# A change to a kernel

A Trainium2 kernel in Tile. Each change is traced through the code before it is run; then its result is given, and at the end why.

## The inputs

From the reference program:

~~~python
D_MODEL = 1024
BATCH = 1
SEQ = 1024
DEPTH = 1
DEC_BATCH = 1
DEC_SEQ = 512
PAST_LEN = 128
D_RNN = D_MODEL
RG_BLOCKS = 16
RG_BW = D_RNN // RG_BLOCKS
RG_C = 8.0
CONV_W = 4
CONV_LEFT = 2
HEAD_DIM = 64
HEADS_PER_GROUP = 8
ATT_GROUPS = ((128, 1), (512, 4), (2048, 16))
N_GROUPS = len(ATT_GROUPS)
ATT_W = N_GROUPS * HEADS_PER_GROUP * HEAD_DIM
ATT_OUT = HEADS_PER_GROUP * HEAD_DIM
ATT_BLOCK = 64
ROT_DIM = HEAD_DIM // 4
ROPE_THETA = 500000.0
D_FF = ((-(-8 * D_MODEL // 3) + 255) // 256) * 256
N_MOD = 6
EPS = 1e-6
NEG_INF = -1e30
IN_SPLITS = (D_RNN, 2 * D_RNN, 2 * D_RNN + ATT_W, 2 * D_RNN + 2 * ATT_W, 2 * D_RNN + 3 * ATT_W)
IN_COLS = 2 * D_RNN + 3 * ATT_W + 2 * D_MODEL
kernel_name = 'griffin_dilated_window_adaln_encoder'
_drawn_inputs = setup_inputs
def setup_inputs(seed: int = 0) -> dict:
    key = jax.random.key(seed)
    ks = jax.random.split(key, 24)
    def nrm(k, shape, s):
        return jax.random.normal(k, shape, jnp.float32) * s
    a0 = jax.random.uniform(ks[15], (DEPTH, 2, D_RNN), jnp.float32, minval=0.9, maxval=0.999)
    return {
        'x_prompt': nrm(ks[0], (BATCH, SEQ, D_MODEL), 1.0),
        'x_sample': nrm(ks[1], (DEC_BATCH, DEC_SEQ, D_MODEL), 1.0),
        'c_prompt': nrm(ks[2], (BATCH, D_MODEL), 1.0),
        'c_sample': nrm(ks[3], (DEC_BATCH, D_MODEL), 1.0),
        'w_ada': nrm(ks[4], (DEPTH, D_MODEL, N_MOD * D_MODEL), 0.5 * D_MODEL ** -0.5),
        'b_ada': nrm(ks[5], (DEPTH, N_MOD * D_MODEL), 0.01),
        'norm1_g': 1.0 + nrm(ks[6], (DEPTH, D_MODEL), 0.02),
        'w_in': nrm(ks[7], (DEPTH, D_MODEL, IN_COLS), D_MODEL ** -0.5),
        'conv_w': nrm(ks[8], (DEPTH, CONV_W, D_RNN), CONV_W ** -0.5),
        'conv_b': nrm(ks[9], (DEPTH, D_RNN), 0.01),
        'rg_wa': nrm(ks[10], (DEPTH, 2, RG_BLOCKS, RG_BW, RG_BW), RG_BW ** -0.5),
        'rg_ba': nrm(ks[11], (DEPTH, 2, RG_BLOCKS, RG_BW), 0.01),
        'rg_wx': nrm(ks[12], (DEPTH, 2, RG_BLOCKS, RG_BW, RG_BW), RG_BW ** -0.5),
        'rg_bx': nrm(ks[13], (DEPTH, 2, RG_BLOCKS, RG_BW), 0.01),
        'rg_lambda': jnp.log(a0) - jnp.log1p(-a0),
        'w_br_rnn': nrm(ks[16], (DEPTH, D_RNN, D_MODEL), D_RNN ** -0.5),
        'w_br_attn': nrm(ks[17], (DEPTH, ATT_OUT, D_MODEL), ATT_OUT ** -0.5),
        'w_out': nrm(ks[18], (DEPTH, D_MODEL, D_MODEL), D_MODEL ** -0.5),
        'norm2_g': 1.0 + nrm(ks[19], (DEPTH, D_MODEL), 0.02),
        'w_ffn_in': nrm(ks[20], (DEPTH, D_MODEL, 2 * D_FF), D_MODEL ** -0.5),
        'w_ffn_out': nrm(ks[21], (DEPTH, D_FF, D_MODEL), D_FF ** -0.5),
        'final_g': 1.0 + nrm(ks[22], (D_MODEL,), 0.02),
    }
def setup_inputs(seed=0):
    import zlib
    import numpy as np
    out = dict(_drawn_inputs(seed))
    spreads = {}
    factors = {'b_ada': 4.696,
     'norm1_g': 8.0,
     'conv_b': 8.0,
     'rg_ba': 41.61,
     'rg_bx': 37.085,
     'norm2_g': 8.0,
     'final_g': 8.057}
    for name, (base, spread) in spreads.items():
        noise = np.random.default_rng([zlib.crc32(name.encode()), seed]).standard_normal(out[name].shape)
        drawn = base * np.exp(spread * noise) if base else spread * noise
        out[name] = __import__('jax').numpy.asarray(drawn.astype(out[name].dtype))
    for name, factor in factors.items():
        out[name] = (out[name] * factor).astype(out[name].dtype)
    return out
~~~

## The kernel

This version passes the check below. Parts that the changes do not touch are left out, as marked.

~~~python
from collections import deque
from contextlib import ExitStack
import numpy as np
import concourse.bass as bass
import concourse.tile as tile
from concourse import mybir
from concourse._compat import with_exitstack
F32 = mybir.dt.float32
F32R = mybir.dt.float32r
BF16 = mybir.dt.bfloat16
AF = mybir.ActivationFunctionType
ALU = mybir.AluOpType
PSUM = bass.MemoryType.PSUM
P = 128
D = 1024
KD = 8
SEQS = ((0, 1024), (1024, 512))
T = 1536
NCH = 3
CH = 512
NT = 12
NFF = 22
HT = 384
EPS = 1e-6
DILS = (1, 4, 16)
BIG = 1e30
FILL, NR, NA = (2, 5), 3, 3
# ... lines 28 to 59 stand in the diff
    x, cT, c, w_ada1, w_ada2, b_ada1, vecs, final_g, w_in, w_bra, w_brb, w_out, w_fi, w_fo, gw,
    rope, mask, ident, y_prompt, y_sample, dbg=None, manual=True,
):
    nc = tc.nc
    v, s, g_, pe, sp = nc.vector, nc.scalar, nc.gpsimd, nc.tensor, nc.sync
    def dram(name, shape):
        if dbg is not None and name in dbg:
# ... lines 67 to 73 stand in the diff
    x1d = dram("x1d", [T, D])
    ffd = dram("ffd", [NFF, P, T])
    h2d = dram("h2d", [2, KD, P, HT])
    hsd = dram("hsd", [7, P, 4, HT])
    gtd = dram("gtd", [2, 2, D])
    if manual:
        ctx.enter_context(tc.manual_schedule())
    const = ctx.enter_context(tc.tile_pool(name="const", bufs=1))
    act1 = ctx.enter_context(tc.tile_pool(name="act1", bufs=6))
    wts = ctx.enter_context(tc.tile_pool(name="wts", bufs=2))
    tmp = ctx.enter_context(tc.tile_pool(name="tmp", bufs=2))
    psm = ctx.enter_context(tc.tile_pool(name="psm", bufs=4, space=PSUM))
    pss = ctx.enter_context(tc.tile_pool(name="pss", bufs=4, space=PSUM))
    def mmb():
        return psm.tile([P, CH], F32, tag="mm", name="mm")
    def sdb():
        return pss.tile([P, CH], F32, tag="sd", name="sd")
    idt = const.tile([P, P], F32, name="idt")
    vec = const.tile([P, 144], F32, name="vec")
    AB = const.tile([P, 4, 2, KD], F32, name="AB")
    mod = const.tile([P, 4, 2, KD], F32, name="mod")
    st = const.tile([P, 64], F32, name="st")
    side = deque()
    debt = [0.0]
    def drive(gen, rate=1.0):
        for _ in gen:
            debt[0] += rate
            while debt[0] >= 1.0:
                debt[0] -= 1.0
                if side:
                    side.popleft()()
    def drain():
        while side:
            side.popleft()()
    class Stream:
        def __init__(self, srcs, pool=wts, shape=(P, KD, P), raw="raw", hi="hi", lo="lo", rb=None):
            self.srcs, self.pool, self.shape = srcs, pool, list(shape)
# ... lines 111 to 119 left out
        def split(self, n, eng=v):
            self.load(n)
            while self.ns < min(n, len(self.srcs)):
                t = self.raws.pop(self.ns)
# ... lines 124 to 128 left out
        def get(self, i):
            self.load(i + 1)
            self.split(i + 1)
            return self.parts.pop(i)
# ... lines 133 to 136 left out
    def split(t, hi, lo, eng=v):
        s.copy(out=hi, in_=t)
        eng.tensor_tensor(out=lo, in0=t, in1=hi.bitcast(F32), op=ALU.subtract)
    def mm3(ps, w, xs, nk, k0=0, first=True, last=True):
        hi, lo = w
        xh, xl = xs
        for k in range(k0, nk):
            a = first and k == 0
            z = last and k == nk - 1
# ... lines 146 to 148 left out
    def rstd(dst, ss, n):
        a = st[:, 32:32 + n]
        b = st[:, 40:40 + n]
        v.tensor_scalar(out=a, in0=ss, scalar1=1.0 / D, scalar2=EPS, op0=ALU.mult, op1=ALU.add)
# ... lines 153 to 156 left out
        v.tensor_scalar(out=b, in0=b, scalar1=-0.5, scalar2=1.5, op0=ALU.mult, op1=ALU.add)
        v.tensor_tensor(out=dst, in0=dst, in1=b, op=ALU.mult)
    sp.dma_start(out=vec, in_=vecs)
    sp.dma_start(out=idt, in_=ident)
    h = []
    WORDER = (0, 3, 1, 4, 2, 5, 6, 7, 8, 9, 10, 11)
    mgs = list(range(52, 68))
    zorder = [mgs.pop(0), mgs.pop(0)]
    for j in range(KD):
        zorder += [j, 8 + j]
        if j in FILL:
            zorder.append(mgs.pop(0))
# ... lines 169 to 175 left out
    p0 = p0s.enter_context(tc.tile_pool(reuse_waits="tile", name="p0", bufs=1))
# ... lines 177 to 181 left out
    v.tensor_copy(out=sel, in_=idt[:2, :2].unsqueeze(2).to_broadcast([2, 2, P]))
# ... lines 183 to 193 left out
    def loadx(t):
        a = p0.tile([P, D], F32, tag="x", bufs=8, name="xt")
        sp.dma_start(out=a, in_=x[t * P:(t + 1) * P, :])
        xt.append(a)
    def norm_sq(t):
        jk = p0.tile([P, D], BF16, tag="jk", name="jk")
        s.activation(out=jk, in_=xt[t], func=AF.Square, accum_out=st[:, t:t + 1])
# ... lines 201 to 232 left out
    def ada_bias(hf, q):
        kr = slice(4 * hf, 4 * hf + 4)
        v.tensor_tensor(out=AB[:, 1, q, kr], in0=AB[:, 1, q, kr], in1=vec[:, 104 + 4 * hf:108 + 4 * hf], op=ALU.add)
    def ada_done(hf):
        kr = slice(4 * hf, 4 * hf + 4)
# ... lines 238 to 245 left out
    def h_tiles():
        h.append(tuple(act1.tile([P, KD, CH], F32R, tag="a", name=nm) for nm in ("hh", "hl")))
    def h_tr(cc, k):
        ps = sdb()
# ... lines 250 to 252 left out
    def h_ev(cc, k, ps):
        hh, hl = h[cc]
        q = 0 if cc < 2 else 1
        tt = p0.tile([P, CH], F32, tag="ht", bufs=3, name="ht")
# ... lines 257 to 298 left out
        hi, lo = w
        ps = mmb()
# ... lines 301 to 303 left out
        mm3(ps, W, X, half, last=False)
        yield None
        mm3(ps, W, X, nk, k0=half, first=False)
        yield ps
    zi = [0]
    def ztile(evac):
        i = zi[0]
        zi[0] += 1
        w = zs.get(i)
        for cc in range(NCH):
            for ps in zgroup(w, cc):
                if ps is not None:
                    evac(ps, cc)
                if cc == 0 and ps is None:
                    zs.ahead(i)
                yield
# ... lines 320 to 351 left out
        ps = [[next(gs[0][e]) for e in range(2)]]
# ... lines 353 to 355 left out
        ps.append([next(gs[1][e]) for e in range(2)])
# ... lines 357 to 388 left out
    with ExitStack() as sc:
        pr = sc.enter_context(tc.tile_pool(reuse_waits="tile", name="pr", bufs=1))
# ... lines 391 to 397 left out
        s.activation(out=tu, in_=tu, func=AF.Exp)
        v.tensor_scalar(out=tb, in0=tu, scalar1=2.0, scalar2=None, op0=ALU.add)
# ... lines 400 to 404 left out
        for n in (15, 13, 11, 9, 7, 5, 3, 1):
            v.tensor_tensor(out=acc, in0=acc, in1=tb, op=ALU.mult)
            v.tensor_scalar(out=acc, in0=acc, scalar1=1.0 / n, scalar2=None, op0=ALU.add)
        v.tensor_tensor(out=acc, in0=acc, in1=tu, op=ALU.mult)
        v.tensor_scalar(out=ta, in0=ta, scalar1=0.0, scalar2=8.0, op0=ALU.max, op1=ALU.mult)
        v.scalar_tensor_tensor(out=acc, in0=acc, scalar=16.0, in1=ta, op0=ALU.mult, op1=ALU.add)
        v.tensor_scalar(out=kk[:, 1], in0=kk[:, 0], scalar1=-1.0, scalar2=None, op0=ALU.mult)
        v.tensor_scalar(out=kk[:, 2], in0=kk[:, 0], scalar1=0.5, scalar2=None, op0=ALU.mult)
        def big(nm, dt=F32):
            return pr.tile([P, T], dt, tag="r", bufs=11, name=nm)
        def xr_evac(xp):
            def f(ps, cc):
                o = 2 + cc * CH if cc < 2 else 1028
                s.copy(out=xp[:, o:o + CH], in_=ps)
            return f
        def gr_evac(gg):
            def f(ps, cc):
                s.copy(out=gg[:, cc * CH:(cc + 1) * CH], in_=ps)
# ... lines 423 to 426 left out
        for i in range(1):
            gparts.append([pr.tile([P, 4, P], F32R, name=f"g{nm}{i}") for nm in ("hi", "lo")])
            for a in gparts[i]:
                v.tensor_copy(out=a, in_=zero)
        def gw_load(j):
# ... lines 432 to 434 left out
            for e in range(2):
                r = slice(64 * e, 64 * e + 64)
                split(a[r], hi[r, :, r], lo[r, :, r])
            return hi, lo
        def rnn_side(j, xp, gwp):
            R = {}
            def conv():
                xc = R["xc"] = big("xc")
                cw = [vec[:, 16 + 4 * j + n:17 + 4 * j + n] for n in range(4)]
                for b0, n, o in ((0, 1024, 0), (1026, 512, 1024)):
                    v.tensor_scalar(out=xc[:, o:o + n], in0=xp[:, b0:b0 + n], scalar1=cw[0],
                                    scalar2=vec[:, 48 + j:49 + j], op0=ALU.mult, op1=ALU.add)
                    for q in range(1, 4):
                        v.scalar_tensor_tensor(out=xc[:, o:o + n], in0=xp[:, b0 + q:b0 + q + n], scalar=cw[q],
                                               in1=xc[:, o:o + n], op0=ALU.mult, op1=ALU.add)
# ... lines 450 to 454 left out
            def gate(cc, dd):
                def f():
                    hi, lo = gwp
                    cols = slice(cc * CH, (cc + 1) * CH)
                    for a, nm in enumerate((f"r{dd}", f"i{dd}")):
                        q = 2 * dd + a
                        ps = sdb()
                        pe.matmul(ps, lhsT=hi[:, q], rhs=R["xh"][:, cols], start=True, stop=False)
                        pe.matmul(ps, lhsT=hi[:, q], rhs=R["xl"][:, cols], start=False, stop=False)
                        pe.matmul(ps, lhsT=lo[:, q], rhs=R["xh"][:, cols], start=False, stop=True)
                        s.activation(out=R[nm][:, cols], in_=ps, func=AF.Sigmoid,
                                     bias=vec[:, 56 + 8 * q + j:57 + 8 * q + j])
                return f
            def decay(dd):
                def f():
                    r, i = R[f"r{dd}"], R[f"i{dd}"]
                    a0 = R[f"a{dd}"] = big("a0")
                    s.activation(out=a0, in_=r, func=AF.Exp, scale=kk[:, 1, dd, j:j + 1])
                    s.activation(out=r, in_=r, func=AF.Tanh, scale=kk[:, 2, dd, j:j + 1])
                    g_.tensor_tensor(out=i, in0=i, in1=R["xc"], op=ALU.mult)
                    v.scalar_tensor_tensor(out=r, in0=a0, scalar=1.0, in1=r, op0=ALU.add, op1=ALU.mult)
                    v.tensor_scalar(out=a0, in0=r, scalar1=-1.0, scalar2=1.0, op0=ALU.mult, op1=ALU.add)
                    v.scalar_tensor_tensor(out=r, in0=a0, scalar=1.0, in1=r, op0=ALU.add, op1=ALU.mult)
# ... lines 478 to 481 left out
            def scan(dd):
                def f():
                    r, i, a0 = R[f"r{dd}"], R[f"i{dd}"], R[f"a{dd}"]
                    v.tensor_tensor(out=i, in0=i, in1=r, op=ALU.mult)
                    for b0, n in SEQS:
                        a_, u_, o_ = a0[:, b0:b0 + n], i[:, b0:b0 + n], r[:, b0:b0 + n]
                        if dd:
                            a_, u_, o_ = a_[:, ::-1], u_[:, ::-1], o_[:, ::-1]
                        v.tensor_tensor_scan(out=o_, data0=a_, data1=u_, initial=0.0, op0=ALU.mult, op1=ALU.add)
# ... lines 491 to 494 left out
            def fin():
                e0 = R["r0"]
                v.tensor_tensor(out=e0, in0=e0, in1=R["r1"], op=ALU.add)
                v.tensor_tensor(out=e0, in0=e0, in1=R["gg"], op=ALU.mult)
                g_.dma_start(out=rnnd[j], in_=e0)
# ... lines 500 to 506 left out
        for j in range(KD + 1):
            if prev:
                _, _, _, ga, d0, d1, rt, ge, s0, s1, fi = prev
                side.extend([nop, ga[0], ga[1], ga[2], ga[3], seq(ga[4], ga[5])])
            if j == KD:
                side.extend([nop, d0, d1, nop, seq(rt, ge), s0, s1, fi])
                break
            xp = pr.tile([P, T + 8], F32, tag="xp", name="xp")
            for o, n in ((0, 2), (1026, 2), (1540, 1)):
                g_.memset(xp[:, o:o + n], 0.0)
            drive(ztile(xr_evac(xp)))
            gwp = gw_load(j)
            cur = rnn_side(j, xp, gwp)
            gg = cur[0]["gg"] = big("gg")
            if prev:
                side.extend([cur[1], d0, d1, cur[2], seq(rt, ge), seq(s0, s1, fi)])
            else:
                side.extend([nop, cur[1], nop, cur[2]])
            drive(ztile(gr_evac(gg)))
            prev = cur
            if j in FILL:
                drive(mg_tile())
        for _ in range(NR):
            drive(mg_tile())
        drain()
# ... lines 532 to 538 stand in the diff
            if cc < 2:
                n = CH // d
                return dst[:, 0:1024].rearrange("p (r l) -> p l r", r=d)[:, cc * n:(cc + 1) * n, :]
            return dst[:, 1024:T].rearrange("p (r l) -> p l r", r=d)
        def seq_len(i):
            return SEQS[0][1] if i < 8 else SEQS[1][1]
        def unfold(dst, cc, d):
            b0, n = SEQS[0] if cc < 2 else SEQS[1]
            o, L = cc * CH - b0, n // d
            a = dst[:, b0:b0 + n].rearrange("p (l r) -> p r l", r=d)
            if L >= CH:
                return a[:, o // L:o // L + 1, o % L:o % L + CH]
            return a[:, o // L:(o + CH) // L, :]
        def unf(t, d):
            return t.rearrange("p (l r) -> p l r", r=d)
        def rope_evac(dst, d, scale):
            def f(ps, cc):
                t1 = pa.tile([P, CH], F32, tag="t1", name="t1")
                sh = pa.tile([P, CH], F32, tag="sh", name="sh")
                cols = slice(cc % 2 * CH, (cc % 2 + 1) * CH)
                v.scalar_tensor_tensor(out=t1, in0=ps, scalar=scale, in1=rp[:, 0, cols], op0=ALU.mult, op1=ALU.mult)
                v.stream_shuffle(sh, ps, SHUF)
                v.scalar_tensor_tensor(out=sh, in0=sh, scalar=scale, in1=rp[:, 1, cols], op0=ALU.mult, op1=ALU.mult)
                v.tensor_tensor(out=fold(dst, cc, d), in0=unf(t1, d), in1=unf(sh, d), op=ALU.add)
            return f
        def v_evac(dst, d):
# ... lines 565 to 649 stand in the diff
                fs = []
                if 0 <= i - 2:
                    fs.append(stC(i - 2))
                if 0 <= i - 1 < NT:
                    fs.append(stB(i - 1))
                if i < NT:
                    fs.append(stA(i))
                slots.append(fs)
# ... lines 658 to 671 stand in the diff
        drain()
    a2 = ctx.enter_context(ExitStack())
    act2 = a2.enter_context(tc.tile_pool(reuse_waits="tile", name="act2", bufs=4))
    def big2(nm, shape, dt=F32R):
        return act2.tile(shape, dt, tag="b", name=nm)
    att = []
    rnn = []
    def ada_slots(sl, first, last):
        def start():
            sp.dma_start(out=sl[:, 0:2, :], in_=c.partition_broadcast(P))
            s.activation(out=sl[:, 0:2, :], in_=sl[:, 0:2, :], func=AF.Silu)
            load(8 * first)
            load(8 * first + 1)
        def load(n):
            sp.dma_start(out=sl[:, 2 + n % 2, :], in_=w_ada2[8 + n])
        def ttr(n, q):
            def f():
                jk = tmp.tile([P, D], BF16, tag="t2", name="jk")
                v.tensor_tensor_reduce(out=jk, in0=sl[:, 2 + n % 2, :], in1=sl[:, q, :], scale=1.0, scalar=0.0,
                                       op0=ALU.mult, op1=ALU.add, accum_out=mod[:, n // 8, q, n % 8:n % 8 + 1])
                if q and n + 2 < 8 * last:
                    load(n + 2)
            return f
        def bias():
            bb = vec[:, 112:144].rearrange("p (a k) -> p a k", k=KD)
            for q in range(2):
                v.tensor_tensor(out=mod[:, first:last, q], in0=mod[:, first:last, q], in1=bb[:, first:last], op=ALU.add)
        return [start] + [ttr(n, q) for n in range(8 * first, 8 * last) for q in range(2)] + [bias]
    def gate_rows(i, m):
        ps = sdb()
        pe.transpose(ps[:16, :P], mod[:, m].rearrange("p a k -> p (a k)"), idt)
        gt = tmp.tile([16, P], F32, tag="t2", name="gt")
        s.copy(out=gt, in_=ps[:16, :P])
        g_.dma_start(out=gtd[i].rearrange("q (k p) -> (q k) p", p=P), in_=gt)
    def ada_second():
        def done():
            g2 = vec[:, 8:16].unsqueeze(1).to_broadcast([P, 2, KD])
            v.scalar_tensor_tensor(out=AB[:, 2], in0=mod[:, 2], scalar=1.0, in1=g2, op0=ALU.add, op1=ALU.mult)
            v.tensor_copy(out=AB[:, 3], in_=mod[:, 1])
        return ada_slots(big2("ada", [P, 4, D], F32), 0, 4) + [done, lambda: gate_rows(0, 0), lambda: gate_rows(1, 3)]
    with ExitStack() as sc:
        pc = sc.enter_context(tc.tile_pool(reuse_waits="tile", name="pc", bufs=2))
        def comb():
            S = {}
            ring = big2("ring", [P, 4096], F32)
            def load(i):
                cc, j = divmod(i, 4)
                S[i] = {}
                for n, g in enumerate((0, 1, 2)):
                    u = (3 * i + (n + 1) % 3) % 8
                    S[i][g] = ring[:, CH * u:CH * (u + 1)]
                    sp.dma_start(out=S[i][g], in_=od[g][j, :, cc * CH:(cc + 1) * CH])
            s3 = ring[:, 3072:3648].rearrange("p (g t m) -> p g t m", g=3, m=16)
            w3 = ring[:, 3648:3936].rearrange("p (g t m) -> p g t m", g=3, m=8)
            u3 = pc.tile([P, NT, 8], F32, name="u3", bufs=1)
            u4 = pc.tile([P, NT, 8], F32, name="u4", bufs=1)
            wp = pc.tile([P, NT, 56], F32, name="wp", bufs=1)
            wT = pc.tile([56, T], F32R, name="wT", bufs=1)
            pick = pc.tile([56, 24, 64], F32R, name="pick", bufs=1)
# ... lines 731 to 759 stand in the diff
                    pe.transpose(ps[:56, t * P:(t + 1) * P], wp[:, 4 * n + t, :], idt)
                cols = slice(n * CH, (n + 1) * CH)
                s.copy(out=wT[:, cols], in_=ps[:56])
                lo = wT[32:56, cols]
                v.tensor_tensor(out=lo, in0=ps[32:56], in1=lo.bitcast(F32), op=ALU.subtract)
            def work(i):
                cc, j = divmod(i, 4)
                o = S[i]
                ps = []
                for g in range(3):
                    ps.append(sdb())
                    pe.matmul(ps[g], lhsT=pick[:, 8 * g + 2 * j:8 * g + 2 * j + 2, :].rearrange("p h m -> p (h m)"),
                              rhs=wT[:, cc * CH:(cc + 1) * CH], start=True, stop=True)
                w = pc.tile([P, CH], F32, tag="w", bufs=1, name="w")
                s.copy(out=w, in_=ps[0])
                g_.tensor_tensor(out=o[0], in0=o[0], in1=w, op=ALU.mult)
                for g in (1, 2):
                    v.tensor_tensor(out=o[g], in0=o[g], in1=ps[g], op=ALU.mult)
                v.tensor_tensor(out=o[1], in0=o[1], in1=o[2], op=ALU.add)
                g_.tensor_tensor(out=o[0], in0=o[0], in1=o[1], op=ALU.add)
            def fin(i):
                cc, j = divmod(i, 4)
                if j == 0:
                    att.append(big2("att", [P, 2, 4, CH]))
                split(S.pop(i)[0], att[cc][:, 0, j], att[cc][:, 1, j])
# ... lines 785 to 792 stand in the diff
                    if i < NT:
                        work(i)
                    if i >= 1:
                        fin(i - 1)
                    if i + 2 < NT:
                        load(i + 2)
                side.append(f)
        comb()
        while mgi[0] < 14:
            drive(mg_tile(), 1.0)
        drain()
    with ExitStack() as sc:
        def rnn_load(cc):
            rh = act1.tile([P, KD, CH], F32R, tag="a", name="rh")
            rl = act1.tile([P, KD, CH], F32R, tag="a", name="rl")
            rnn.append((rh, rl))
# ... lines 809 to 813 left out
            for k in range(0, KD, 4):
                side.append(lambda k=k: f(k))
            for k in range(0, KD, 2):
                side.append(lambda k=k: g(k))
# ... lines 818 to 824 left out
        def gload(n):
            if n < KD * NCH:
                j, cc = glist[n]
                r = []
                for e in range(2):
                    t = pb.tile([P, CH], F32, tag=f"g{e}", bufs=2, name="gt")
                    g_.dma_start(out=t, in_=gated[8 * e + j, :, cc * CH:(cc + 1) * CH])
                    r.append(t)
                gq.append(r)
        i0 = zi[0]
        wl = [zs.get(i0), zs.get(i0 + 1)]
        def last2():
            for cc in range(NCH):
# ... lines 838 to 847 left out
                if cc == 1:
                    side.append(lambda: (was.load(2), wbs.load(1), gload(0), gload(1)))
                rnn_load(cc)
        drive(last2(), 1.5)
        def mgroup(wa, wb, j, cc):
# ... lines 853 to 857 left out
            for ps in zgroup(wb, cc, (att[cc][:, 0], att[cc][:, 1]), 4):
                if ps is not None:
                    v.tensor_tensor(out=ga, in0=ps, in1=ga, op=ALU.mult)
                    t = tmp.tile([P, CH], F32, tag="t2", name="mo")
                    g_.tensor_tensor(out=t, in0=gr, in1=ga, op=ALU.add)
                    g_.dma_start(out=mergd[j, :, cc * CH:(cc + 1) * CH], in_=t)
                yield
        raws = deque()
        def wload(k):
            a = wts.tile([P, D], F32, tag="raw", name="woraw")
            sp.dma_start(out=a, in_=w_out[k])
            raws.append(a)
        def wo_load():
            def f(k):
                if k % 4 == 0:
                    wo.append(tuple(act1.tile([P, 4, D], F32R, tag="a", name=nm) for nm in ("woh", "wol")))
# ... lines 874 to 879 left out
            for k in range(KD):
                side.append(lambda k=k: f(k))
        def merge():
            ww = {}
            for n, (j, cc) in enumerate(glist):
                if cc == 0:
                    ww[j] = was.get(j), wbs.get(j)
                if n == len(glist) - 3:
                    while side:
                        side.popleft()()
# ... lines 890 to 904 left out
        side.extend(ada_second())
        drive(merge(), 0.9)
# ... lines 907 to 917 left out
    PROD = (
        (1, ("u1", "g0", ALU.add), ("11", "22", ALU.add)),
        (2, ("u0", "u1", ALU.add), ("11", None, None)),
        (5, ("g0", "g1", ALU.add), ("22", None, None)),
        (6, ("u0", "g0", ALU.subtract), ("11", "12", ALU.add)),
        (7, ("g1", "u1", ALU.subtract), ("21", "22", ALU.add)),
        (4, ("u1", None, None), ("21", "11", ALU.subtract)),
        (3, ("g0", None, None), ("12", "22", ALU.subtract)),
# ... lines 926 to 935 left out
        hi, lo = (x[:, :, cols] for x in cparts(place[0][c]))
# ... lines 937 to 941 left out
        g_.tensor_tensor(out=t, in0=quads[a], in1=quads[b], op=op)
        s.copy(out=hi, in_=t)
# ... lines 944 to 948 left out
    def wo_tile(n, t):
# ... lines 950 to 968 left out
        for e in range(2):
            cols = slice(e * CH, (e + 1) * CH)
# ... lines 971 to 977 left out
        def scale():
            v.tensor_scalar(out=xin, in0=xin, scalar1=st[:, 48 + n % 2:49 + n % 2], scalar2=None, op0=ALU.mult)
        def half(b):
            def f():
# ... lines 982 to 984 left out
                for m in range(4):
                    k = 4 * b + m
                    s.activation(out=raw[n % 3][:, k], in_=ps[:, m * P:(m + 1) * P], func=AF.Identity,
                                 scale=AB[:, 2, q, k:k + 1], bias=AB[:, 3, q, k:k + 1])
# ... lines 989 to 1001 left out
    order = []
# ... lines 1003 to 1009 left out
    class Slots:
# ... lines 1011 to 1014 left out
        def at(self, i):
# ... lines 1016 to 1030 left out
        def get(self, i):
            self.load(i + 1)
            self.split(i + 1)
            return self.at(i)
# ... lines 1035 to 1048 left out
    nsum, nbuilt, sums, late = [0], [0], {}, []
# ... lines 1050 to 1089 left out
    with ExitStack() as sc:
# ... lines 1091 to 1094 left out
        halves = [(c, b) for c in range(7) if PROD[c][2][1] is not None for b in range(2)]
# ... lines 1096 to 1189 left out
    with ExitStack() as sc:
        po = sc.enter_context(tc.tile_pool(reuse_waits="tile", name="po", bufs=1))
        fgb = po.tile([P, D], F32, name="fgb")
# ... lines 1193 to 1195 left out
        for cc in range(NCH):
            q = 0 if cc < 2 else 1
            if q not in gt2:
                gt2[q] = po.tile([P, D], F32, tag="gt", name="gt2")
                sp.dma_start(out=gt2[q], in_=gtd[1, q:q + 1, :].partition_broadcast(P).rearrange("p a d -> p (a d)"))
            pp = [[(mmb if t < 2 else sdb)() for e in range(2)] for t in range(4)]
            xin = [po.tile([P, D], F32, tag="xin", bufs=8, name="xo") for t in range(4)]
            xs = [po.tile([P, D], F32, tag="xs", bufs=8, name="xs") for t in range(4)]
            for t in range(4):
                g_.dma_start(out=xin[t], in_=x1d[(4 * cc + t) * P:(4 * cc + t + 1) * P, :])
            last = cc == NCH - 1
            NK = NFF // 2 - (2 if last else 0)
            def prod(t, kp, parts, es=(0, 1)):
                fh, fl, wh, wl_ = parts
                cols = slice(t * P, (t + 1) * P)
                for k2 in range(2):
                    k = 2 * kp + k2
                    for (lt, w) in ((fh, wh), (fh, wl_), (fl, wh)):
                        for e in es:
                            pe.matmul(pp[t][e], lhsT=lt[:, k2, cols], rhs=w[:, k2, e * CH:(e + 1) * CH],
                                      start=(k == 0 and lt is fh and w is wh), stop=(k == NFF - 1 and lt is fl))
            for kp in range(NK):
                parts = ffs.get(n) + fos.get(n)
# ... lines 1219 to 1224 left out
                if side:
                    side.popleft()()
            def scale(t, pp=pp, xs=xs, q=q):
                for e in range(2):
                    cols = slice(e * CH, (e + 1) * CH)
                    v.tensor_tensor(out=xs[t][:, cols], in0=pp[t][e], in1=gt2[q][:, cols], op=ALU.mult)
            def dest(t):
                return y_prompt[0, t * P:(t + 1) * P, :] if t < 8 else y_sample[0, (t - 8) * P:(t - 7) * P, :]
            def post(t, cc=cc, xin=xin, xs=xs):
                a = xin[t]
                for e in range(2):
                    cols = slice(e * CH, (e + 1) * CH)
                    v.tensor_tensor(out=a[:, cols], in0=a[:, cols], in1=xs[t][:, cols], op=ALU.add)
                    s.activation(out=xs[t][:, cols], in_=a[:, cols], func=AF.Square,
                                 accum_out=st[:, 8 * e + t:8 * e + t + 1])
                v.tensor_tensor(out=st[:, 16 + t:17 + t], in0=st[:, t:t + 1], in1=st[:, 8 + t:9 + t], op=ALU.add)
                rstd(st[:, 20 + t:21 + t], st[:, 16 + t:17 + t], 1)
                for e in range(2):
                    cols = slice(e * CH, (e + 1) * CH)
                    v.scalar_tensor_tensor(out=a[:, cols], in0=a[:, cols], scalar=st[:, 20 + t:21 + t],
                                           in1=fgb[:, cols], op0=ALU.mult, op1=ALU.mult)
                    g_.dma_start(out=dest(4 * cc + t)[:, cols], in_=a[:, cols])
            def post_half(t, e):
                a, b = xin[t], xs[t]
                cols = slice(e * CH, (e + 1) * CH)
                v.tensor_tensor(out=b[:, cols], in0=pp[t][e], in1=gt2[q][:, cols], op=ALU.mult)
                v.tensor_tensor(out=a[:, cols], in0=a[:, cols], in1=b[:, cols], op=ALU.add)
                s.activation(out=pp[t][e], in_=a[:, cols], func=AF.Square,
                             accum_out=st[:, 8 * e + t:8 * e + t + 1])
                (v if e and t == 3 else g_).tensor_tensor(out=b[:, cols], in0=a[:, cols], in1=fgb[:, cols], op=ALU.mult)
            def post_last(t0, n):
                v.tensor_tensor(out=st[:, 16 + t0:16 + t0 + n], in0=st[:, t0:t0 + n], in1=st[:, 8 + t0:8 + t0 + n],
                                op=ALU.add)
                rstd(st[:, 20 + t0:20 + t0 + n], st[:, 16 + t0:16 + t0 + n], n)
                for t in range(t0 + n - 1, t0 - 1, -1):
# ... lines 1260 to 1262 left out
                    for e in range(2):
                        cols = slice(e * CH, (e + 1) * CH)
                        (s, sp)[e].dma_start(out=dest(4 * cc + t)[:, cols], in_=a[:, cols])
            if last:
                parts = [ffs.get(n + i) + fos.get(n + i) for i in range(2)]
# ... lines 1268 to 1276 left out
            else:
                for t in range(4):
                    scale(t)
                for t in range(4):
                    side.append(lambda t=t, f=post: f(t))
def tiled(w, m=P):
    k, n = w.shape
    return np.ascontiguousarray(w.reshape(k // P, P, n // m, m).transpose(2, 1, 0, 3)).reshape(n // m, P, (k // P) * m)
def cols(a):
    return np.ascontiguousarray(a.reshape(-1, KD, P).transpose(2, 0, 1)).reshape(P, -1)
def layouts(i):
    i = {k: np.asarray(a) for k, a in i.items()}
    w_ada, b_ada = i["w_ada"][0], i["b_ada"][0]
    o = {}
    o["x"] = np.concatenate([i["x_prompt"][0], i["x_sample"][0]], 0)
    o["c"] = np.concatenate([i["c_prompt"], i["c_sample"]], 0)
    o["cT"] = np.ascontiguousarray(o["c"].reshape(2, KD, P).transpose(2, 1, 0))
    sc1 = w_ada[:, D:2 * D].reshape(4, 2, P, 2, CH).transpose(3, 0, 2, 1, 4)
    o["w_ada1"] = np.ascontiguousarray(sc1).reshape(2, 4, P, D)
    rest = np.concatenate([w_ada[:, :D], w_ada[:, 2 * D:]], 1)
    o["w_ada2"] = np.ascontiguousarray(rest.T.reshape(40, P, D))
    o["b_ada1"] = np.ascontiguousarray(np.broadcast_to(b_ada[D:2 * D], (2, D)))
    rb = np.stack([i["rg_ba"][0], i["rg_bx"][0]], 1).reshape(4, D)
    conv_w = i["conv_w"][0].reshape(4, KD, P).transpose(2, 1, 0).reshape(P, 32)
    o["vecs"] = np.concatenate([
        cols(i["norm1_g"][0]), cols(i["norm2_g"][0]), conv_w, cols(i["conv_b"][0]),
        cols(rb), cols(i["rg_lambda"][0]), cols(b_ada[:D]), cols(b_ada[2 * D:].reshape(4, D))], 1)
# ... lines 1304 to 1308 left out
    fi = tiled(i["w_ffn_in"][0])
    o["w_fi"] = np.ascontiguousarray(np.stack([fi[:NFF], fi[NFF:]], 1)).reshape(2 * NFF, P, D)
    o["w_fo"] = i["w_ffn_out"][0].reshape(NFF, P, D)
    gw = np.stack([i["rg_wa"][0], i["rg_wx"][0]], 1).reshape(4, KD, 2, 64, 64)
    o["gw"] = np.ascontiguousarray(gw.transpose(1, 2, 3, 0, 4)).reshape(KD, P, 4, 64)
    o.update(constants())
    return o
def constants():
    inv = np.float32(500000.0) ** (-(np.arange(0, 16, 2, dtype=np.float32) / np.float32(16)))
    pos = np.arange(1024).astype(np.float32)
    ang = inv[:, None] * pos[None, :]
    rope = np.zeros((P, 2, 1024), np.float32)
    rope[:, 0] = 1.0
    for e in (0, 64):
# ... lines 1323 to 1334 stand in the diff
_OUTS = [((1, 1024, 1024), "float32"), ((1, 512, 1024), "float32")]
def kernel(**inputs):
    import concourse.bacc as bacc
    from concourse.bass_utils import run_bass_kernel_spmd
    nc = bacc.Bacc("TRN2", target_bir_lowering=False, num_devices=1)
    host = layouts(inputs)
    arrays, args = {}, []
    for name in _INS:
        a = np.ascontiguousarray(host[name])
        arrays[f"in_{name}_dram"] = a
        args.append(nc.dram_tensor(f"in_{name}_dram", a.shape, mybir.dt.from_np(a.dtype), kind="ExternalInput").ap())
    for i, (shape, dtype) in enumerate(_OUTS):
        dt = mybir.dt.from_np(np.dtype(dtype))
        args.append(nc.dram_tensor(f"out_{i}_dram", shape, dt, kind="ExternalOutput").ap())
# ... lines 1349 to 1352 left out
~~~

## The check

Each version is built for the chip and then run in the instruction-level simulator with its race detector on. The run must end, and the outputs must be finite and agree with the reference within bounds. A version can fail by a data race, a semaphore race, a deadlock, NaN or inf, wrong values, a read of memory that it has not written, or a refusal by the build. The simulator fills memory that was never written with NaN and refuses most reads of bytes that still belong to an earlier tile. Tile gives a tile its slot at its first write; tiles of one tag take their slots in the order in which the code first writes them, while other ready work may be reordered; a deadlock over slots is found when the kernel is built.

## Change 1, to the kernel above

~~~diff
--- before.py
+++ after.py
@@ -28,32 +28,17 @@
 SHUF = list(range(8, 16)) + list(range(8)) + list(range(16, 32))
 def att_plan(g):
     d = DILS[g]
-    blocks, tiles = [], []
-    if g == 2:
-        for i in range(NT):
-            blocks.append((P * i, P))
-            tiles.append((P * i, P, 256 if i < 8 else 384, [(i, 0, P)]))
-        return blocks, tiles
+    units = []
     for base, n in SEQS:
         L = n // d
-        for r in range(d):
-            b = base + r * L
-            if L == P:
-                blocks.append((b, P))
-                tiles.append((b, P, 64, [(len(blocks) - 1, 0, P)]))
-                continue
-            edges = [0] + list(range(64, L, P)) + [L]
-            first = len(blocks)
-            for a, e in zip(edges[:-1], edges[1:]):
-                blocks.append((b + a, e - a))
-            for i in range(L // P):
-                lo, hi = max(0, P * i - 64), min(L, P * i + 192)
-                use = []
-                for m in (first + i, first + i + 1):
-                    o, w = blocks[m]
-                    use.append((m, o - b - lo, w))
-                tiles.append((b + lo, hi - lo, 64 if i == 0 else 0, use))
-    return blocks, tiles
+        if L <= 64:
+            units += [(base + o, 64, 64 if L == 64 else 192) for o in range(0, n, 64)]
+            continue
+        for o in range(0, n, 64):
+            k = o % L
+            lo, hi = max(0, k - 64), min(L, k + 128)
+            units.append((base + o - k + lo, hi - lo, lo - k + 64))
+    return units
 @with_exitstack
 def encoder_kernel(
     ctx: ExitStack, tc: tile.TileContext,
@@ -67,7 +52,7 @@
             return dbg[name]
         return tc.dram_tile(shape, F32, name=name)
     od = [dram(f"od{g}", [4, P, T]) for g in range(3)]
-    statd = dram("statd", [3, T, 16])
+    statd = dram("statd", [3, T, 2, 8])
     rnnd = dram("rnnd", [KD, P, T])
     gated = dram("gated", [16, P, T])
     mergd = dram("mergd", [KD, P, T])
@@ -532,7 +517,7 @@
     with ExitStack() as sc:
         pa = sc.enter_context(tc.tile_pool(reuse_waits="tile", name="pa", bufs=2))
         rp = pa.tile([P, 2, 1024], F32, name="rp", bufs=1)
-        mk = pa.tile([P, 512], F32, name="mk", bufs=1)
+        mk = pa.tile([P, 256], F32, name="mk", bufs=1)
         sp.dma_start(out=rp, in_=rope)
         sp.dma_start(out=mk, in_=mask)
         def fold(dst, cc, d):
@@ -565,85 +550,104 @@
             def f(ps, cc):
                 s.copy(out=fold(dst, cc, d), in_=unf(ps, d))
             return f
+        hs = (slice(0, 64), slice(64, P))
+        sms = [pa.tile([P, 384], F32, name=f"sm{n}", bufs=1) for n in range(2)]
+        pts = [pa.tile([P, 2, 4, 64], F32, name=f"pt{n}", bufs=1) for n in range(2)]
+        pss2 = [pa.tile([P, 2, 2, 64], F32, name=f"ps{n}", bufs=1) for n in range(2)]
+        for a in sms + pts + pss2:
+            g_.memset(a, 0.0)
+        vblocks = ([P * n for n in range(NT + 1)],
+                   [P * n for n in range(9)] + [P * n + 64 for n in range(8, NT)],
+                   [P * n + 64 for n in range(NT)])
         def att_side(g, j, qf, kf, vf, sg):
-            blocks, tiles = att_plan(g)
-            order = [b for b in range(len(blocks)) if blocks[b][1] == P] + \
-                    [b for b in range(len(blocks)) if blocks[b][1] != P]
-            nfull = sum(1 for b in blocks if b[1] == P)
-            pos = {b: n for n, b in enumerate(order)}
-            vt = pa.tile([P, 16, P], F32, tag="vt", name="vt")
-            def vts(lo, hi):
+            units = att_plan(g)
+            vt = pa.tile([P, NT + 1, P], F32, tag="vt", name="vt")
+            starts = vblocks[g]
+            def vts(lo):
                 def f():
                     ps = sdb()
-                    n0 = order[lo]
-                    w = blocks[n0][1]
-                    for n in range(lo, hi):
-                        o, w = blocks[order[n]]
-                        pe.transpose(ps[:w, (n - lo) * P:(n - lo + 1) * P], vf[:, o:o + w], idt)
-                    s.copy(out=vt[:w, lo:hi, :], in_=ps[:w, :(hi - lo) * P].rearrange("p (n m) -> p n m", m=P))
+                    n = min(lo + 4, len(starts)) - lo
+                    w = min(P, T + 64 - starts[lo])
+                    for m in range(n):
+                        pe.transpose(ps[:w, m * P:(m + 1) * P], vf[:, starts[lo + m]:starts[lo + m] + w], idt)
+                    s.copy(out=vt[:w, lo:lo + n, :], in_=ps[:w, :n * P].rearrange("p (n m) -> p n m", m=P))
                 return f
-            slots = []
-            for a, b in ((0, nfull), (nfull, len(order))):
-                for lo in range(a, b, 4):
-                    slots.append([vts(lo, min(lo + 4, b))])
+            slots = [[vts(lo)] for lo in range(0, len(starts), 4)]
             S = {}
+            def kind(i):
+                n0, n1 = units[2 * i][1], units[2 * i + 1][1]
+                if n0 == 64:
+                    return "small"
+                return {(192, 192): "inner", (128, 192): "first", (192, 128): "last", (128, 128): "only"}[n0, n1]
             def stA(i):
                 def f():
-                    ks, n, mc, use = tiles[i]
-                    ps = [sdb(), sdb()]
-                    sm = pa.tile([P, 2, 256], F32, tag="sm", bufs=2, name="sm")
-                    for e in range(2):
-                        r = slice(64 * e, 64 * e + 64)
-                        pe.matmul(ps[e][:, :n], lhsT=qf[r, P * i:P * i + P], rhs=kf[r, ks:ks + n],
-                                  start=True, stop=True)
-                    for e in range(2):
-                        v.tensor_tensor_reduce(out=sm[:, e, :n], in0=ps[e][:, :n], in1=mk[:, mc:mc + n],
-                                               scale=1.0, scalar=BIG, op0=ALU.add, op1=ALU.min,
-                                               accum_out=sg[:, i, 4 * j + e:4 * j + e + 1])
-                    for e in range(2):
-                        s.activation(out=sm[:, e, :n], in_=sm[:, e, :n], func=AF.Exp, scale=-1.0,
-                                     bias=sg[:, i, 4 * j + e:4 * j + e + 1], accum_out=sg[:, i, 4 * j + 2 + e:4 * j + 3 + e])
-                    S[i] = sm
+                    ps = sdb()
+                    sm = sms[i % 2]
+                    at = []
+                    for u in (2 * i, 2 * i + 1):
+                        ks, n, mc = units[u]
+                        o = 192 if u % 2 else 192 - n
+                        at.append((u, slice(o, o + n), slice(mc, mc + n)))
+                        for h in hs:
+                            pe.matmul(ps[h, o:o + n], lhsT=qf[h, 64 * u:64 * u + 64], rhs=kf[h, ks:ks + n],
+                                      start=True, stop=True)
+                    for u, c, m in at:
+                        v.tensor_tensor_reduce(out=sm[:, c], in0=ps[:, c], in1=mk[:, m], scale=1.0, scalar=BIG,
+                                               op0=ALU.add, op1=ALU.min, accum_out=sg[:, u, 2 * j:2 * j + 1])
+                    for u, c, m in at:
+                        s.activation(out=sm[:, c], in_=sm[:, c], func=AF.Exp, scale=-1.0, bias=sg[:, u, 2 * j:2 * j + 1],
+                                     accum_out=sg[:, u, 2 * j + 1:2 * j + 2])
                 return f
             def stB(i):
                 def f():
-                    use = tiles[i][3]
-                    sm = S[i]
-                    ps = sdb().rearrange("p (b e m) -> p b e m", b=2, e=2)
-                    pt = pa.tile([P, 2, 2, P], F32, tag="pt", name="pt")
-                    for b, (m, o, w) in enumerate(use):
-                        for e in range(2):
-                            pe.transpose(ps[:w, b, e, :], sm[:, e, o:o + w], idt)
-                    if len(use) == 2 and use[0][2] == use[1][2]:
-                        v.tensor_copy(out=pt, in_=ps)
+                    sm, k = sms[i % 2], kind(i)
+                    ps = sdb()[:, :384].rearrange("p (n e q) -> p n e q", e=2, q=64)
+                    cs = {"small": (128,), "only": (64, 192)}.get(k, (0, P, 256))
+                    for n, c in enumerate(cs):
+                        pe.transpose(ps[:, n].rearrange("p e q -> p (e q)"), sm[:, c:c + P], idt)
+                    if k == "only":
+                        pt = pa.tile([P, 2, 2, 64], F32, tag="po", name="po")
+                        v.tensor_copy(out=pt.rearrange("p e u q -> p u e q"), in_=ps[:, :2])
+                    elif k == "small":
+                        pt = pss2[i % 2]
+                        for u in range(2):
+                            v.tensor_copy(out=pt[hs[u], :, u], in_=ps[hs[u], 0])
                     else:
-                        for b, (m, o, w) in enumerate(use):
-                            v.tensor_copy(out=pt[:w, b], in_=ps[:w, b])
+                        pt = pts[i % 2]
+                        v.tensor_copy(out=pt[:, :, 0:4:3].rearrange("p e u q -> p u e q"), in_=ps[:, 0:3:2])
+                        for u in range(2):
+                            v.tensor_copy(out=pt[hs[u], :, 2 - u], in_=ps[hs[u], 1])
                     S[i] = pt
                 return f
             def stC(i):
                 def f():
-                    use = tiles[i][3]
-                    pt = S.pop(i)
+                    pt, k = S.pop(i), kind(i)
                     tt = i % 4
                     if tt == 0:
                         S["o"] = sdb()
-                    ps = S["o"]
-                    for b, (m, o, w) in enumerate(use):
-                        for e in range(2):
-                            h = slice(64 * e, 64 * e + 64)
-                            pe.matmul(ps[h, tt * P:(tt + 1) * P], lhsT=vt[:w, pos[m], h], rhs=pt[:w, b, e, :],
-                                      start=(b == 0), stop=(b == len(use) - 1))
+                    ps = S["o"][:, tt * P:(tt + 1) * P]
+                    every = slice(0, P)
+                    if k in ("small", "only"):
+                        mms = [(every, i + (g == 1), 0)]
+                    elif k == "first":
+                        mms = [(every, i + 1, 2), (hs[1], i, 0)]
+                    else:
+                        mms = [(every, i, 0), (every if k == "inner" else hs[0], i + 1, 2)]
+                    for x, (kr, b, n) in enumerate(mms):
+                        for e, h in enumerate(hs):
+                            pe.matmul(ps[h], lhsT=vt[kr, b, h], rhs=pt[kr, e, n:n + 2].rearrange("p u q -> p (u q)"),
+                                      start=x == 0, stop=x == len(mms) - 1)
                     if tt == 3:
                         if i == 3:
                             S["of"] = pa.tile([P, T], F32, tag="of", bufs=1, name="of")
                         of = S["of"]
-                        s.copy(out=unfold(of, i // 4, DILS[g]), in_=ps.rearrange("p (r l) -> p r l", l=min(CH, seq_len(i) // DILS[g])))
+                        s.copy(out=unfold(of, i // 4, DILS[g]), in_=S["o"].rearrange("p (r l) -> p r l", l=min(CH, seq_len(i) // DILS[g])))
                         if i > 3:
                             lo, hi = (0, 1024) if i == 7 else (1024, T)
                             g_.dma_start(out=od[g][j, :, lo:hi], in_=of[:, lo:hi])
                         if i == NT - 1 and j == 3:
-                            g_.dma_start(out=statd[g].rearrange("(t p) m -> p t m", p=P), in_=sg)
+                            for e in range(2):
+                                g_.dma_start(out=statd[g, :, e].rearrange("(u q) m -> q u m", q=64), in_=sg[hs[e]])
                 return f
             nv = len(slots)
             for i in range(NT + 2):
@@ -658,14 +662,15 @@
             for fs in slots:
                 side.append(lambda fs=fs: [f() for f in fs])
         for g in range(3):
-            sg = pa.tile([P, NT, 16], F32, tag="sg", bufs=2, name="sg")
+            sg = pa.tile([P, 2 * NT, 8], F32, tag="sg", bufs=2, name="sg")
             for j in range(4):
                 qf = pa.tile([P, T], F32, tag="qk", bufs=4, name="qf")
                 kf = pa.tile([P, T], F32, tag="qk", bufs=4, name="kf")
-                vf = pa.tile([P, T], F32, tag="vf", bufs=1, name="vf")
+                vf = pa.tile([P, T + 64], F32, tag="vf", bufs=1, name="vf")
+                g_.memset(vf[:, :64], 0.0)
                 drive(ztile(rope_evac(qf, DILS[g], -0.125)))
                 drive(ztile(rope_evac(kf, DILS[g], 1.0)))
-                drive(ztile(v_evac(vf, DILS[g])))
+                drive(ztile(v_evac(vf[:, 64:], DILS[g])))
                 att_side(g, j, qf, kf, vf, sg)
         for _ in range(NA):
             drive(mg_tile())
@@ -731,29 +736,29 @@
             g_.memset(wp[:, :, 24:32], 0.0)
             for r, c0 in ((slice(0, 32), 0), (slice(32, 56), 32)):
                 n = r.stop - r.start
-                g_.tensor_copy(out=pick[r], in_=idt[r, c0:c0 + 24].unsqueeze(2).to_broadcast([n, 24, 64]))
+                v.tensor_copy(out=pick[r], in_=idt[r, c0:c0 + 24].unsqueeze(2).to_broadcast([n, 24, 64]))
             def weights():
                 for g in range(3):
                     for b0, n in SEQS:
-                        src = statd[g, b0:b0 + n].rearrange("(r t l) m -> l r t m", r=DILS[g], l=P // DILS[g])
+                        src = statd[g, b0:b0 + n].rearrange("t e m -> t (e m)").rearrange("(r t l) m -> l r t m", r=DILS[g], l=P // DILS[g])
                         sp.dma_start(out=s3[:, g, b0 // P:(b0 + n) // P, :], in_=src)
             def weights2():
-                sv = s3.rearrange("p g t (j a e) -> p g a (t j) e", a=2, e=2)
-                wv = w3.rearrange("p g t (j e) -> p g (t j) e", e=2)
-                uv, uw = (a.rearrange("p t (j e) -> p (t j) e", e=2) for a in (u3, u4))
-                v.tensor_tensor(out=uv, in0=sv[:, 0, 0], in1=sv[:, 1, 0], op=ALU.min)
-                v.tensor_tensor(out=uv, in0=uv, in1=sv[:, 2, 0], op=ALU.min)
+                sv = s3.rearrange("p g t (h a) -> p g a t h", a=2)
+                v.tensor_tensor(out=u3, in0=sv[:, 0, 0], in1=sv[:, 1, 0], op=ALU.min)
+                v.tensor_tensor(out=u3, in0=u3, in1=sv[:, 2, 0], op=ALU.min)
                 for g in range(3):
-                    v.tensor_tensor(out=wv[:, g], in0=uv, in1=sv[:, g, 0], op=ALU.subtract)
+                    v.tensor_tensor(out=w3[:, g], in0=u3, in1=sv[:, g, 0], op=ALU.subtract)
                 s.activation(out=w3, in_=w3, func=AF.Exp)
-                v.tensor_tensor(out=uv, in0=wv[:, 0], in1=sv[:, 0, 1], op=ALU.mult)
+                v.tensor_tensor(out=u3, in0=w3[:, 0], in1=sv[:, 0, 1], op=ALU.mult)
                 for g in (1, 2):
-                    v.tensor_tensor(out=uw, in0=wv[:, g], in1=sv[:, g, 1], op=ALU.mult)
-                    v.tensor_tensor(out=uv, in0=uv, in1=uw, op=ALU.add)
+                    v.tensor_tensor(out=u4, in0=w3[:, g], in1=sv[:, g, 1], op=ALU.mult)
+                    v.tensor_tensor(out=u3, in0=u3, in1=u4, op=ALU.add)
                 v.reciprocal(out=u3, in_=u3)
                 for o in (0, 32):
                     for g in range(3):
-                        v.tensor_tensor(out=wp[:, :, o + 8 * g:o + 8 * g + 8], in0=w3[:, g], in1=u3, op=ALU.mult)
+                        w = wp[:, :, o + 8 * g:o + 8 * g + 8].rearrange("p t (j e) -> p t e j", e=2)
+                        a, b = (x.rearrange("p t (e j) -> p t e j", e=2) for x in (w3[:, g], u3))
+                        v.tensor_tensor(out=w, in0=a, in1=b, op=ALU.mult)
             def weights3(n):
                 ps = sdb()
                 for t in range(4):
@@ -785,8 +790,9 @@
             weights()
             load(0)
             load(1)
-            side.extend([lambda: None] * 5)
+            side.extend([lambda: None] * 6)
             side.append(weights2)
+            side.extend([lambda: None] * 1)
             side.append(lambda: [weights3(n) for n in range(3)])
             for i in range(NT + 1):
                 def f(i=i):
@@ -1323,12 +1329,10 @@
         for a in (0, 8):
             rope[e + a:e + a + 8, 0] = np.cos(ang)
             rope[e + a:e + a + 8, 1] = np.sin(ang) * (-1.0 if a == 0 else 1.0)
-    mask = np.zeros((P, 512), np.float32)
-    p, q = np.arange(P)[:, None], np.arange(256)[None, :]
-    mask[:, :256] = np.where((q - p >= 0) & (q - p <= P), 0.0, BIG)
-    k = np.arange(P)[None, :]
-    mask[:, 256:384] = np.where(p // 64 == k // 64, 0.0, BIG)
-    mask[:, 384:] = np.where(p // 32 == k // 32, 0.0, BIG)
+    p, q = np.arange(P)[:, None] % 64, np.arange(192)[None, :]
+    mask = np.zeros((P, 256), np.float32)
+    mask[:, :192] = np.where((q - p >= 0) & (q - p <= P), 0.0, BIG)
+    mask[:, 192:] = np.where(p // 32 == q[:, :64] // 32, 0.0, BIG)
     return {"rope": rope, "mask": mask, "ident": np.eye(P, dtype=np.float32)}
 _INS = ["x", "cT", "c", "w_ada1", "w_ada2", "b_ada1", "vecs", "final_g", "w_in", "w_bra", "w_brb", "w_out", "w_fi",
         "w_fo", "gw", "rope", "mask", "ident"]
~~~

### Trace

1. Hunks in order.
 - `att_plan`: now a list of 64-query units `(key start, n, mask col)`.
 - `statd`: [3,T,16] becomes [3,T,2,8].
 - `mk`: 512 to 256 columns.
 - `att_side`: persistent `sms`, `pts`, `pss2`; `vblocks`; `vt` 16 to 13 blocks; one PSUM bank per `stA`, `stB`; new matmul lists in `stC`; statistics stored by two DMAs.
 - Loop: `sg` [P,24,8]; `vf` T+64 wide with a `g_.memset` of its first 64 columns; tag `vf` keeps bufs=1.
 - `comb`: `pick` copied on `v`; `weights2` re-indexed; two more empty slots.
 - `constants`: new mask.

2. Units. g0, L=1024: k=0 gives lo 0, hi 128, (0,128,64). k=64 gives (0,192,0). k=960 gives lo 896, hi 1024, (896,128,0). Pairs are first, inner, last. g1: L=256 gives n=128,192,192,128, hence first, last. L=128 gives 128,128 with mask columns 64 and 0, hence only. g2: L=64 gives (.,64,64), L=32 gives (.,64,192). Every g has 24 units and 12 pairs, and `kind` covers every pair.

3. Mask. Column q stands for key k-64+q, row p%64 for query k+p, and `0 <= q-p <= 128` is a distance of at most 64. For L=64, columns 64..127 give q-p from 1 to 127, all open. Columns 192.. are block diagonal by 32. Reads end at 256, the width of `mk`. The mask agrees with the old window.

4. `stA` PSUM. The even unit takes columns 192-n..191, the odd one 192..192+n-1, at most 384 of 512. Head e writes partitions 64e..64e+63 with its operands at the same partitions. Do two row tiles now collide in a bank? The vendor sentence on the Trainium skill's PSUM page is per bank, yet the collision measured there is within one bank × quadrant, and here row tile 0 always writes quadrants 0-1 and row tile 64 quadrants 2-3. A later `start=True` clears bits, not data, so earlier columns survive. Some risk stays only if the detector is coarser than the quadrant.

5. `stB`, inner. `sm` 0..127 is even, keys k-64..k+63. 256..383 is odd, keys k+64..k+191. 128..255 holds even keys k+64..k+127 (rows 0-63 after the transpose) and odd keys k..k+63 (rows 64-127). `pt` index 0 and 3 take the outer blocks by `0:4:3`. `pt[hs[u], :, 2 - u]` puts the even part at index 2, rows 0-63, and the odd part at index 1, rows 64-127. The other halves stay zero from the memset, since nothing else writes them.

6. `stC`. V block n starts at column 128n of `vf`, which is key 128n-64. Block i is keys k-64..k+63 and block i+1 keys k+64..k+191. `(every,i,0)` uses indices 0,1, and `(…,i+1,2)` indices 2,3, which match step 5. For first, `sm` 0..63 is stale or zero, and only rows `hs[1]` of block i are used. For last, columns 320..383 are stale, and only rows `hs[0]` of block i+1 are used. Stale values never enter a sum.

7. The other kinds. "only": transposes at 64 and 192 cover exactly 64..319; V index i+1, i=8 gives 9, start 1088, key 1024. "small": columns 128..255; V start 128i+64, key 128i; `pss2` is block diagonal over zero. Both correct.

8. V edges. g0, lo=12: start 1536, w=64, one block; pair 11 is last and reads block 12 in rows 0-63 only. g1, lo=12: start 1472, w=128, end 1600 = T+64. g2 has 12 blocks. The pad columns 0..63 are read by block 0's transpose and are written by the memset. No unwritten bytes are read.

9. Accumulation. x=0 starts and covers all 128 columns of its tt on each head's quadrants; x=1 adds. Other tt groups of the bank are complete by then. The hs[1] matmul shares rows 64-127 with the full-row one, so it is not a disjoint row tile running beside it.

10. Reuse by parity. The slot order is stC(i-2), stB(i-1), stA(i). `sms[i%2]` was last read by stB(i-2), one slot earlier. `pts[(i-1)%2]` was last read by stC(i-3). These are the same tiles, so Tile orders the accesses.

11. `vf`, bufs=1. The memset is now the first write and stands before the drives that issue the previous `vf`'s transposes from `side`. Formerly the first write was in the third drive. Does a slot cycle form? The memset holds the GpSimd queue until those `vts` finish. They need the old `vf` (written by `s.copy` earlier), an `sd` bank emptied by ScalarE or VectorE, and `vt` (bufs=2). They come at the first four yields of the q tile. The g_ work of `side`, the `od` and `statd` stores, comes later in the slots. The q evacuation uses only `v`; its `qk` slot (4) was read last by attention already issued. No shown producer of the old transposes sits behind the memset on GpSimd. The body of `ahead` is left out, but it prepares the next tile, not this one. The old readers can proceed and the memset follows.

12. Slot counts. Each unit set gives 4+14, 4+14, 3+14 slots against 3×6=18 yields, so `side` is empty before the next `att_side`, as formerly.

13. Names and space. `sm0/1, pt0/1, ps0/1` are distinct names like the existing `g{nm}{i}`. Per partition: `vt` −3072, `mk` −1024, `sm` −1024, `pt` 4096 to 4096+2048+2048, `vf` +256. The net is −768 bytes.

14. Statistics. `sg` partition 64e+q, unit u, column 2j+a is stored at token 64u+q, [e, 2j+a]. Read flattened, this is 8e+2j+a; `(h a)` gives h=4e+j. The final multiply views `wp` as (j e) and its inputs as (e j), so weights land at 2j+e, where `pick` reads 8g+2j+e. `weights2` precedes load(2), which reuses ring slots 6 and 7 over `s3`. DRAM write and read are tracked under one name.

15. Operands. `v` may write `pick` and read `idt` on equal quadrants. GpSimd touches no PSUM. The DVE copies have one PSUM input.

16. Weighing. No certain fault appears. The riskiest new access is the early `g_.memset(vf[:, :64])` on a single slot, closed by the old `vts` depending on nothing behind it on GpSimd. The second is two heads in one bank, closed by disjoint quadrants. The forecast is a pass, with a slot deadlock as the main residual risk.

Verdict before the run: it passes the check (chance of passing: 76 in 100).

### Result

The version passed the check.

## Why change 1 passed

A near version failed with a data race:

~~~text
PsumBankConflict: PSUM bank conflict (core 0): PE WRITE(sd_3913) and the earlier PE WRITE(sd_3913) both use PSUM bank 4, partitions 0-31, and nothing orders them: the earlier instruction is PE instruction #2405 and engine PE is only synchronized with PE instructions through #2386. PSUM collision: two Tensor Engine matmuls from different row tiles (stationary operands at SBUF partitions 64 and 0, tiling mode 64x64) write the same PSUM bank quadrant (partitions 0-63 and 0-63) without ordering. The PE array runs different row tiles of one tiling mode concurrently; on trn2 this is NRT error 1004 (PSUM_COLLISION) at 4 or more fp32 columns per matmul and silently wrong sums at 1-2 columns.
[cut]
~~~

From that version to this one:

~~~diff
--- before.py
+++ after.py
@@ -551,32 +551,45 @@
                 s.copy(out=fold(dst, cc, d), in_=unf(ps, d))
             return f
+        hs = (slice(0, 64), slice(64, P))
+        sms = [pa.tile([P, 384], F32, name=f"sm{n}", bufs=1) for n in range(2)]
+        pts = [pa.tile([P, 2, 4, 64], F32, name=f"pt{n}", bufs=1) for n in range(2)]
+        pss2 = [pa.tile([P, 2, 2, 64], F32, name=f"ps{n}", bufs=1) for n in range(2)]
+        for a in sms + pts + pss2:
+            g_.memset(a, 0.0)
+        vblocks = ([P * n for n in range(NT + 1)],
+                   [P * n for n in range(9)] + [P * n + 64 for n in range(8, NT)],
+                   [P * n + 64 for n in range(NT)])
         def att_side(g, j, qf, kf, vf, sg):
             units = att_plan(g)
-            small = DILS[g] == 16
-            vt = pa.tile([P, NT, P], F32, tag="vt", name="vt")
+            vt = pa.tile([P, NT + 1, P], F32, tag="vt", name="vt")
+            starts = vblocks[g]
             def vts(lo):
                 def f():
                     ps = sdb()
-                    for n in range(4):
-                        pe.transpose(ps[:, n * P:(n + 1) * P], vf[:, (lo + n) * P:(lo + n + 1) * P], idt)
-                    s.copy(out=vt[:, lo:lo + 4, :], in_=ps.rearrange("p (n m) -> p n m", m=P))
+                    n = min(lo + 4, len(starts)) - lo
+                    w = min(P, T + 64 - starts[lo])
+                    for m in range(n):
+                        pe.transpose(ps[:w, m * P:(m + 1) * P], vf[:, starts[lo + m]:starts[lo + m] + w], idt)
+                    s.copy(out=vt[:w, lo:lo + n, :], in_=ps[:w, :n * P].rearrange("p (n m) -> p n m", m=P))
                 return f
-            slots = [[vts(lo)] for lo in range(0, NT, 4)]
+            slots = [[vts(lo)] for lo in range(0, len(starts), 4)]
             S = {}
-            hs = (slice(0, 64), slice(64, P))
-            def halves(i):
-                return (False, False) if small else (units[2 * i][1] == 192, units[2 * i + 1][1] == 192)
+            def kind(i):
+                n0, n1 = units[2 * i][1], units[2 * i + 1][1]
+                if n0 == 64:
+                    return "small"
+                return {(192, 192): "inner", (128, 192): "first", (192, 128): "last", (128, 128): "only"}[n0, n1]
             def stA(i):
                 def f():
                     ps = sdb()
-                    sm = pa.tile([P, 384], F32, tag="sm", bufs=2, name="sm")
-                    at, o = [], 0
-                    for u in ((2 * i, 2 * i + 1) if small else (2 * i + 1, 2 * i)):
+                    sm = sms[i % 2]
+                    at = []
+                    for u in (2 * i, 2 * i + 1):
                         ks, n, mc = units[u]
+                        o = 192 if u % 2 else 192 - n
                         at.append((u, slice(o, o + n), slice(mc, mc + n)))
                         for h in hs:
                             pe.matmul(ps[h, o:o + n], lhsT=qf[h, 64 * u:64 * u + 64], rhs=kf[h, ks:ks + n],
                                       start=True, stop=True)
-                        o += n
                     for u, c, m in at:
                         v.tensor_tensor_reduce(out=sm[:, c], in0=ps[:, c], in1=mk[:, m], scale=1.0, scalar=BIG,
@@ -585,46 +598,44 @@
                         s.activation(out=sm[:, c], in_=sm[:, c], func=AF.Exp, scale=-1.0, bias=sg[:, u, 2 * j:2 * j + 1],
                                      accum_out=sg[:, u, 2 * j + 1:2 * j + 2])
-                    S[i] = sm
                 return f
             def stB(i):
                 def f():
-                    sm = S[i]
-                    ps = sdb()
-                    before, after = halves(i)
-                    pt = pa.tile([P, 3, P], F32, tag="pt", name="pt")
-                    if small:
-                        cs = [0]
+                    sm, k = sms[i % 2], kind(i)
+                    ps = sdb()[:, :384].rearrange("p (n e q) -> p n e q", e=2, q=64)
+                    cs = {"small": (128,), "only": (64, 192)}.get(k, (0, P, 256))
+                    for n, c in enumerate(cs):
+                        pe.transpose(ps[:, n].rearrange("p e q -> p (e q)"), sm[:, c:c + P], idt)
+                    if k == "only":
+                        pt = pa.tile([P, 2, 2, 64], F32, tag="po", name="po")
+                        v.tensor_copy(out=pt.rearrange("p e u q -> p u e q"), in_=ps[:, :2])
+                    elif k == "small":
+                        pt = pss2[i % 2]
+                        for u in range(2):
+                            v.tensor_copy(out=pt[hs[u], :, u], in_=ps[hs[u], 0])
                     else:
-                        no = units[2 * i + 1][1]
-                        cs = [no + (64 if before else 0), 0]
-                        if before or after:
-                            cs.insert(1, no - 64)
-                    for n, c in enumerate(cs):
-                        pe.transpose(ps[:, n * P:(n + 1) * P], sm[:, c:c + P], idt)
-                    n = len(cs)
-                    v.tensor_copy(out=pt[:, :n], in_=ps[:, :n * P].rearrange("p (n m) -> p n m", m=P))
-                    S[i] = pt, n
+                        pt = pts[i % 2]
+                        v.tensor_copy(out=pt[:, :, 0:4:3].rearrange("p e u q -> p u e q"), in_=ps[:, 0:3:2])
+                        for u in range(2):
+                            v.tensor_copy(out=pt[hs[u], :, 2 - u], in_=ps[hs[u], 1])
+                    S[i] = pt
                 return f
             def stC(i):
                 def f():
-                    pt, n = S.pop(i)
-                    before, after = halves(i)
+                    pt, k = S.pop(i), kind(i)
                     tt = i % 4
                     if tt == 0:
                         S["o"] = sdb()
                     ps = S["o"][:, tt * P:(tt + 1) * P]
-                    mms = []
-                    if small:
-                        mms += [(hs[x], i, (lambda h, x=x: pt[hs[x], 0, h]), hs[x]) for x in range(2)]
+                    every = slice(0, P)
+                    if k in ("small", "only"):
+                        mms = [(every, i + (g == 1), 0)]
+                    elif k == "first":
+                        mms = [(every, i + 1, 2), (hs[1], i, 0)]
                     else:
-                        mms.append((slice(0, P), i, lambda h: pt[:, 0:n:n - 1, h], slice(0, P)))
-                        if before:
-                            mms.append((hs[1], i - 1, lambda h: pt[hs[1], 1, h], hs[0]))
-                        if after:
-                            mms.append((hs[0], i + 1, lambda h: pt[hs[0], 1, h], hs[1]))
-                    for x, (kr, b, w, cols) in enumerate(mms):
-                        for h in hs:
-                            pe.matmul(ps[h, cols], lhsT=vt[kr, b, h], rhs=w(h), start=small or x == 0,
-                                      stop=small or x == len(mms) - 1)
+                        mms = [(every, i, 0), (every if k == "inner" else hs[0], i + 1, 2)]
+                    for x, (kr, b, n) in enumerate(mms):
+                        for e, h in enumerate(hs):
+                            pe.matmul(ps[h], lhsT=vt[kr, b, h], rhs=pt[kr, e, n:n + 2].rearrange("p u q -> p (u q)"),
+                                      start=x == 0, stop=x == len(mms) - 1)
                     if tt == 3:
                         if i == 3:
@@ -656,8 +667,9 @@
                 qf = pa.tile([P, T], F32, tag="qk", bufs=4, name="qf")
                 kf = pa.tile([P, T], F32, tag="qk", bufs=4, name="kf")
-                vf = pa.tile([P, T], F32, tag="vf", bufs=1, name="vf")
+                vf = pa.tile([P, T + 64], F32, tag="vf", bufs=1, name="vf")
+                g_.memset(vf[:, :64], 0.0)
                 drive(ztile(rope_evac(qf, DILS[g], -0.125)))
                 drive(ztile(rope_evac(kf, DILS[g], 1.0)))
-                drive(ztile(v_evac(vf, DILS[g])))
+                drive(ztile(v_evac(vf[:, 64:], DILS[g])))
                 att_side(g, j, qf, kf, vf, sg)
         for _ in range(NA):
~~~

The likeliest place to break was `stC`, where several matmuls build one output in one bank. In the near version the inner case ran `(hs[1], i - 1, …)` and then `(hs[0], i + 1, …)`, and the small case ran `hs[0]` then `hs[1]`. Each looped `for h in hs` into the same head partitions. So 64-row stationary tiles at partitions 64 and 0 wrote one bank quadrant unordered, which is what the message reports ("partitions 64 and 0, tiling mode 64x64"). The inner pair of g=0 is the likely one, as the message does not name it.

This version shifts the V blocks by 64 (`vblocks`, the `vf` pad) and zero-fills `pts` and `pss2`, so inner and small now use `every`, all 128 rows, as only does; in the near version that kind already ran one full-height matmul per head. A half-row matmul remains only as `hs[1]` in first and `hs[0]` in last. The opposite half can follow only in a new tile, whose `stC` matmuls wait for `pt`, which `v` copies after transposes that PE issued behind the earlier half. In `stA` both row tiles share a bank, but `ps[h, …]` with `qf[h, …]` keeps tile 0 on partitions 0-63 and tile 64 on 64-127.

The rule is in the message and on the Trainium skill's PSUM page, as measured per bank × quadrant. That page also quotes AWS forbidding it per bank. The chip's view of `stA` is not run.

The trace in hindsight. The forecast was right. Steps 4 and 9 decided it: disjoint quadrants in `stA`, and in `stC` the half-row matmul beside a full-row one. Step 9 tests only `hs[1]` within one tile. It does not follow `hs[0]` of a last tile to `hs[1]` of the following first tile, which the wait for `pt` separates. The recount gives −3072−1024−1024+4096+256 = −768 bytes, and 18, 18 and 17 slots against 18 yields. Step 11 rests partly on the left-out body of `ahead`. The pass settles its slot-deadlock doubt and the doubt in step 4 about a coarser detector. It does not settle the per-bank AWS wording for a chip.

To carry over. When attention products are split into half-height matmuls, list the writes to each PSUM bank quadrant with their stationary start partitions, across tile boundaries too, and check that tiles at 0 and 64 of one tiling mode never follow each other there, directly or with a full-row matmul between, without a wait that shows the earlier one complete or an explicit drain.
